# A change to a kernel

A Trainium2 kernel in raw Bass. Each change is traced through the code before it is run; then its result is given, and at the end why.

## The inputs

From the reference program:

~~~python
D_MODEL = 1024
BATCH = 1
SEQ = 512
DEPTH = 1
D_A = 512
HEAD_DIM_A = 128
N_HEADS_A = D_A // HEAD_DIM_A
CHUNK_A = 64
N_HEADS_B = 8
HEAD_DIM_B = 64
D_B = N_HEADS_B * HEAD_DIM_B
IDX_HEADS = 8
IDX_DIM = 64
TOPK_MAX = 256
Q_BLOCK = 128
N_BUCKETS = 32
MAX_DISTANCE = 128
ALPHA = (2 * DEPTH) ** 0.25
BETA = (8 * DEPTH) ** -0.25
LN_EPS = 1e-5
RMS_EPS = 1e-6
SPLITS = [D_A, D_A, D_A, D_A, D_B, D_B, D_B, D_B, IDX_HEADS * IDX_DIM, IDX_DIM, IDX_HEADS, D_MODEL, D_MODEL]
N_IN = sum(SPLITS)
kernel_name = "hgrn2_dsa_gated_hybrid_deepnorm"
_drawn_inputs = setup_inputs
def setup_inputs(seed: int = 0) -> dict:
    key = jax.random.key(seed)
    ks = jax.random.split(key, 12)
    f32 = jnp.float32
    x = jax.random.normal(ks[0], (BATCH, SEQ, D_MODEL), f32)
    w_in = jax.random.normal(ks[1], (DEPTH, D_MODEL, N_IN), f32) * D_MODEL ** -0.5
    b_in = jax.random.normal(ks[2], (DEPTH, N_IN), f32) * 0.02
    w_up_a = jax.random.normal(ks[3], (DEPTH, D_A, D_MODEL), f32) * (D_A ** -0.5) * BETA
    w_up_b = jax.random.normal(ks[4], (DEPTH, D_B, D_MODEL), f32) * (D_B ** -0.5) * BETA
    w_out = jax.random.normal(ks[5], (DEPTH, D_MODEL, D_MODEL), f32) * (D_MODEL ** -0.5) * BETA
    lb_logits = jax.random.normal(ks[6], (DEPTH, D_A), f32) * 0.5
    norm_a_g = 1.0 + 0.02 * jax.random.normal(ks[7], (DEPTH, D_A), f32)
    rel_bias = jax.random.normal(ks[8], (N_BUCKETS, N_HEADS_B), f32) * 0.5
    ln_g = 1.0 + 0.02 * jax.random.normal(ks[9], (DEPTH, D_MODEL), f32)
    ln_b = 0.02 * jax.random.normal(ks[10], (DEPTH, D_MODEL), f32)
    return {"x": x, "w_in": w_in, "b_in": b_in, "w_up_a": w_up_a, "w_up_b": w_up_b, "w_out": w_out,
            "lb_logits": lb_logits, "norm_a_g": norm_a_g, "rel_bias": rel_bias, "ln_g": ln_g, "ln_b": ln_b}
def setup_inputs(seed=0):
    import zlib
    import numpy as np
    out = dict(_drawn_inputs(seed))
    spreads = {}
    factors = {'b_in': 8.0,
     'w_up_b': 2.876,
     'norm_a_g': 8.0,
     'rel_bias': 8.0,
     'ln_g': 2.845,
     'ln_b': 2.92}
    for name, (base, spread) in spreads.items():
        noise = np.random.default_rng([zlib.crc32(name.encode()), seed]).standard_normal(out[name].shape)
        drawn = base * np.exp(spread * noise) if base else spread * noise
        out[name] = __import__('jax').numpy.asarray(drawn.astype(out[name].dtype))
    for name, factor in factors.items():
        out[name] = (out[name] * factor).astype(out[name].dtype)
    return out
~~~

## The kernel

This version passes the check below. Parts that the changes do not touch are left out, as marked.

~~~python
from contextlib import ExitStack
import numpy as np
import concourse.bass as bass
from concourse import mybir
F32 = mybir.dt.float32
F32R = mybir.dt.float32r
I32 = mybir.dt.int32
ALU = mybir.AluOpType
ACT = mybir.ActivationFunctionType
P = 128
D_MODEL, SEQ, DEPTH = 1024, 512, 1
D_A = D_B = 512
HEADS_A, HEADS_B, HEADS_I = 4, 8, 8
TOPK = min(256, SEQ // 4)
BUCKETS, MAX_DISTANCE = 32, 128
ALPHA = (2 * DEPTH) ** 0.25
LN_EPS, RMS_EPS = 1e-5, 1e-6
KT = D_MODEL // P
TB = SEQ // P
UW = 256
QSCALE = 64 ** -0.5
WSCALE = HEADS_I ** -0.5
NEG = -1e30
TAKEN = -3e38
F_FLOOR = -40.0
SEG = 64
NSEG = SEQ // SEG
LEVELS = (64, 32, 16, 8, 4, 2, 1)
UNITS = ["kiwi", "qi0", "qi1", "zb0", "b11", "b21", "zb1", "t1", "za0", "t2", "za1", "t3", "qb0", "t4", "kb0",
         "b22", "qb1", "kb1", "fa0", "fa1", "qa0", "qa1", "ga0", "ga1", "ga2", "ga3",
         "gb0", "gb1", "gb2", "gb3", "up0", "up1", "up2", "up3"]
NMAIN = len(UNITS)
PAIRS = KT // 2
HALF = SEQ // 2
OUT_BLOCKS = ("b11", "b12", "b21", "b22")
OUT_WEIGHTS = ("b11", "b21", "t1", "t2", "b22", "t3", "t4")
VI_BLOCKS = ("b11", "b21", "t1", "t2", "t3", "t4", "b22")
VI_BANK_FREE = {"t1": "b11", "t2": "b21", "t3": "t1", "t4": "t3", "b22": "t2"}
QUARTERS = [2 if n in VI_BLOCKS else 4 for n in UNITS]
STARTS = [sum(QUARTERS[:u]) for u in range(NMAIN + 1)]
NQ = STARTS[NMAIN]
AT = [(u, j) for u in range(NMAIN) for j in range(QUARTERS[u])]
LEAVING = {}
for _u in range(1, NMAIN):
    for _i in range(2):
        LEAVING.setdefault(STARTS[_u] + (_i + 1) * QUARTERS[_u] // 2, []).append((_u, _i))
OUT_ORDER = tuple((n, i) for n in range(len(OUT_WEIGHTS)) for i in range(2))
COLUMNS = {"qa": 0, "fa": 512, "ia": 1024, "za": 1536, "qb": 2048, "kb": 2560, "vb": 3072, "zb": 3584,
           "qi": 4096, "ki": 4608, "wi": 4672, "ga": 4680, "gb": 5704}
WKI = 64 + HEADS_I
W_ROWS = [n for n in UNITS[1:] if n[0] != "t"] + ["b12"] + ["out_" + n for n in OUT_BLOCKS]
NPROJ = [sum(n != "kiwi" and n not in VI_BLOCKS and not n.startswith("up") for n in UNITS[:u]) for u in range(NMAIN + 1)]
DOTS = [(b, h) for b in range(1, TB) for h in range(HEADS_I)]
ITEMS = [(b, 4 * g + h) for g in range(2) for b in range(TB) for h in range(4)]
GROUPS = [(g, b) for g in range(2) for b in range(TB)]
QK0 = len(DOTS)
TREE0 = QK0 + len(ITEMS)
N_CONSTS = 6
T5W = 3 * P
TREE = [("lv", m) for m in range(7)]
NTREE = len(TREE)
EARLY_HI = {22: 67, 23: 71}
LO_FROM = {24: 79}
SLOTS = {21: 2, **{u: (u + 1) % 2 for u in range(22, NMAIN)}}
Q_DOTS = 4 * 3
Q_ITEM = [(50, 61)[i // 16] + 4 * (i % 16 // 2) // 3 for i in range(len(ITEMS))]
Q_ATTEND = [Q_ITEM[4 * (i // 4) + 3] + 3 for i in range(len(ITEMS))]
Q_GROUP = [Q_ATTEND[4 * n + 3] + 1 for n in range(len(GROUPS))]
# ... lines 69 to 83 stand in the diff
X_HI_AT = {13: 0, 25: 1, 26: 2, 27: 3}
X_LO_AT = {15: 0, 26: 1, 28: 2, 30: 3}
ON_POOL = ((), (0, 1), (1,), ())
ROUNDS = TOPK // 8
FIRST = ((0, 1), (1, 2), (2, 4), (4, 6), (6, 8))
WARM = 10
DMA_SCRATCH, CONST_BYTES, ALIGNED = 4096, 128, 6144
FAR_COPIES = [sum(b >= 2 and h % 4 < 2 for b, h in ITEMS[:i + 1]) for i in range(len(ITEMS))]
def topk_rounds():
    plan = {}
    for b, first, per in ((1, 20, 1.25), (2, 31, 1.2), (3, 43, 1.15)):
        for r in range(ROUNDS):
            plan.setdefault(first + int(r / per), []).append((b, r))
    return plan
def hybrid_kernel(nc, x_t, x_tok, w_units, w_kiwi, b_cols, b_ia, b_vb, lb_cols, g_cols, rel_bias,
                  ln_g, ln_b, one_hot, ident, causal, tree_masks, out):
    with ExitStack() as ctx:
        def sb(name, shape, dt=F32, stack=ctx):
            return stack.enter_context(nc.sbuf_tensor(name, shape, dt))
        def sem(name):
            return ctx.enter_context(nc.semaphore(name))
        sb("align", [P, (ALIGNED - DMA_SCRATCH - CONST_BYTES) // 4])
        x_hi, x_lo = (sb(n, [P, KT, SEQ], F32R) for n in ("x_hi", "x_lo"))
        w_raw = sb("w_raw", [P, 2, KT * UW])
        w_parts, x_raw, gate_a, s_hi = [], [], [], []
        for n in ("hi", "lo"):
            with ExitStack() as s:
                w_parts.append(sb(f"w_{n}", [P, 3, KT, UW], F32R, s))
            with ExitStack() as s:
                sb(f"two_slots_{n}", [P, 2 * KT * UW], stack=s)
                with ExitStack() as s2:
                    x_raw.append(sb(f"x_raw_{n}", [P, KT // 2, SEQ], stack=s2))
                with ExitStack() as s2:
                    gate_a.append(sb(f"gate_a_{n}", [P, KT // 2, SEQ], stack=s2))
                if n == "hi":
                    with ExitStack() as s2:
                        q_hi_g0 = sb("q_hi_g0", [P, 4, SEQ], F32R, s2)
                with ExitStack() as s2:
                    s_hi.append(sb(f"s_hi_{n}", [P, 2, 4, HALF], F32R, s2))
            sb(f"over_{n}", [P, 3 * KT * UW])
        w_hi, w_lo = w_parts
        z_a = sb("z_a", [P, HEADS_A, SEQ])
        z_b = sb("z_b", [P, HEADS_B // 2, SEQ])
        U1 = 78 * 1024 + 512
        with ExitStack() as s:
            with ExitStack() as s2:
                k_hi2, k_lo2 = (sb(n, [P, SEQ], F32R, s2) for n in ("k_hi2", "k_lo2"))
            q_lo_01 = sb("q_lo_01", [P, 2, SEQ], F32R, s)
            with ExitStack() as s2:
                relus = sb("relus", [P, 2, SEQ], stack=s2)
            q_lo_23 = sb("q_lo_23", [P, 2, SEQ], F32R, s)
            score = {b: sb(f"score{b}", [P, (b + 1) * P], stack=s) for b in range(1, TB)}
            wi_t = score[TB - 1][64:WKI, :]
            with ExitStack() as s2:
                q_hl = sb("q_hl", [P, HEADS_I, SEQ], F32R, s2)
            with ExitStack() as s2:
                xs_late = sb("xs_late", [P, 4, 4, HALF], F32R, s2)
            q_hi_g1, q_lo_g1 = (sb(n, [P, 4, SEQ], F32R, s) for n in ("q_hi_g1", "q_lo_g1"))
            v_b = sb("v_b", [P, TB, D_B], stack=s)
            with ExitStack() as s2:
                kiwi_raw = sb("kiwi_raw", [P, KT, WKI], stack=s2)
                kiwi_hi, kiwi_lo = (sb(n, [P, KT, WKI], F32R, s2) for n in ("kiwi_hi", "kiwi_lo"))
# ... lines 146 to 191 left out
            mix = sb("mix", [P, 2, SEQ], stack=s)
# ... lines 193 to 222 left out
        lb = sb("lb", [P, 7, HEADS_A])
# ... lines 224 to 235 left out
        out_banks = {"b11": c11_bank, "b21": c11_bank, "t1": c12_bank, "t2": m6_bank, "b22": c12_bank,
                     "t3": c21_bank, "t4": c21_bank}
        vi_banks = {n: out_bank if n in ("b11", "t1", "t3", "t4") else turn_bank for n in VI_BLOCKS}
# ... lines 239 to 242 left out
        x_in = [sem(f"x_in{k}") for k in range(KT)]
# ... lines 244 to 251 left out
        consts_in, table_in, row_out, t5_in = sem("consts_in"), sem("table_in"), sem("row_out"), sem("t5_in")
# ... lines 253 to 259 left out
        lb_step, lb_exp, lb_log, dve_step = (sem(n) for n in ("lb_step", "lb_exp", "lb_log", "dve_step"))
# ... lines 261 to 281 left out
        mix_done, m_hi_done, m_lo_done = (sem(n) for n in ("mix_done", "m_hi_done", "m_lo_done"))
        diag_full, diag_out, far_full, far_copied = (sem(n) for n in ("diag_full", "diag_out", "far_full", "far_copied"))
        s_raw_done, s_hi_done, s_lo_done = sem("s_raw_done"), sem("s_hi_done"), sem("s_lo_done")
# ... lines 285 to 288 left out
        out_hi, out_lo = sem("out_hi"), sem("out_lo")
# ... lines 290 to 299 left out
        def raw(u):
            return kiwi_raw if u == 0 else w_raw[:, u % 2, :].rearrange("p (k n) -> p k n", k=KT)
# ... lines 302 to 354 left out
        def items_at(q):
            return [i for i in range(len(ITEMS)) if Q_ITEM[i] == q]
# ... lines 357 to 376 left out
        def tree_at(q):
            return [(p, n) for p in range(2) for n in range(NTREE) if Q_TREE[p] + TREE_AT[n] == q]
# ... lines 379 to 408 left out
        def out_raw(name):
            if name in ("b22", "t3"):
                u = UNITS.index({"b22": "up2", "t3": "up3"}[name])
                return w_raw[:, u % 2, :].rearrange("p (j n) -> p j n", j=PAIRS)
            return {"b11": z_a, "t1": z_b, "b21": b21_raw, "t2": z_a, "t4": z_b}[name][:]
# ... lines 414 to 431 left out
        def vi_stationary(name, j, i):
            c = slice(i * P, i * P + P)
            if name in ("b11", "b21", "t4"):
                k = {"b11": 0, "b21": PAIRS, "t4": PAIRS}[name] + j
                c = slice(HALF + i * P, HALF + i * P + P) if name == "t4" else c
# ... lines 437 to 458 left out
        def out_stationary(name, j, i):
            c = slice(i * P, i * P + P)
            if name in ("b11", "b21", "t4"):
                odd = {"b11": 0, "b21": 1, "t4": 1}[name]
                c = slice(HALF + i * P, HALF + i * P + P) if name == "t4" else c
                hi, lo = m_part(2 * j + odd)
                return hi[:, c], lo[:, c]
            k = {"t3": 0, "t1": 1, "t2": 2, "b22": 3}[name]
# ... lines 467 to 473 left out
        def level_distance(engine, p, lv):
            h = LEVELS[lv]
            c = groups(flat(cum[:, 2 * p:2 * p + 2, :]), h)
            if h == 1:
                return engine.tensor_tensor(groups(dec[:, lv % 2, :], h)[:, :, 1:2], c[:, :, 1:2], c[:, :, 0:1],
                                            ALU.subtract)
            return engine.tensor_tensor(groups(dec[:, lv % 2, :], h), c,
                                        c[:, :, h - 1:h].broadcast_to([P, 2 * SEQ // (2 * h), 2 * h]), ALU.subtract)
        block = ctx.enter_context(nc.Block())
        @block.sync
        def _(sp):
            def load_half(u, a):
                c = slice(a * KT // 2 * UW, (a + 1) * KT // 2 * UW)
# ... lines 487 to 495 left out
            for k in range(KT):
# ... lines 497 to 500 left out
                if k == 2:
                    sp.dma_start(flat(kiwi_raw[:, KT // 2:KT, :]), w_kiwi[:, KT // 2 * WKI:]).then_inc(kiwi_in[1], 16)
# ... lines 503 to 510 left out
            for u in range(2, NMAIN):
# ... lines 512 to 522 left out
                if u == 3:
                    for dst, src in ((lb[:, 0, :], lb_cols), (g_a[:], g_cols), (causal_sb[:], causal),
                                     (masks_sb[:], tree_masks), (bias_ia[:], b_ia.partition_broadcast(P)),
                                     (bias_vb[:], b_vb.partition_broadcast(P))):
                        sp.dma_start(dst, src).then_inc(consts_in, 16)
                if u == 4:
                    for name in ("t1", "t3", "t2"):
# ... lines 530 to 535 left out
                if UNITS[u] == "up2":
                    load_out("t1")
                if u == 7:
                    begin_sum("t4")
# ... lines 540 to 547 left out
            load_out("t2")
# ... lines 549 to 551 left out
            load_out("t3")
            wait_out_lo(sp, 2, 4)
            load_out("t4")
# ... lines 555 to 564 left out
        def _(pe):
# ... lines 566 to 575 left out
            def quarter_f(u, i, j):
# ... lines 577 to 579 left out
                for k in range(4 * j, 4 * j + 4):
                    if i == 0:
                        wait_piece(u, k)
                    mm = split_product(proj_bank[i][:], w_hi[:, slot(u), k, c], w_lo[:, slot(u), k, c],
                                       x_hi[:, k, :], x_lo[:, k, :], k == 0, k == KT - 1)
                if j == 1:
                    mm.then_inc(part_done, 1)
            def opening():
                def kiwi(k):
                    dst, first, last = kiwi_bank[0:WKI, :], k == 0, k == KT - 1
# ... lines 590 to 596 left out
                def first_qi(i, k):
# ... lines 598 to 606 left out
                    return nc.tensor.matmul(dst, w_lo[:, 1, k, c], x_hi[:, k, :], start=False, stop=(k == KT - 1))
                for k in range(KT // 2):
# ... lines 609 to 611 left out
                for k in range(KT // 2, KT):
                    done = kiwi(k)
                    if k < KT - 1:
                        first_qi(0, k)
                done.then_inc(part_done, 1)
                first_qi(0, KT - 1).then_inc(part_done, 1)
                for k in range(KT // 2, KT):
                    done = first_qi(1, k)
                done.then_inc(part_done, 1)
            def quarter_block(u, i):
# ... lines 622 to 629 left out
                first = name != "t4"
# ... lines 631 to 654 left out
            def quarter_up(u, i, j):
# ... lines 656 to 664 left out
                else:
                    pe.wait_ge(mix_done, fill // 2 - 1)
# ... lines 667 to 710 left out
            def attend(i):
# ... lines 712 to 715 left out
                if h == 0:
                    wait_block_out(pe, ("b21", "t4")[b // 2], b % 2)
                if i == 0:
                    wait_block_out(pe, "t4", 0)
                if n == 1:
                    wait_block_out(pe, "t4", 1)
# ... lines 722 to 851 left out
            for n, i in OUT_ORDER:
                name = OUT_WEIGHTS[n]
                bank, (b_hi, b_lo) = out_banks[name][i], out_weights(n)
                first = name in ("b11", "t1", "t2")
# ... lines 856 to 859 left out
                elif name == "t1":
                    pe.wait_ge(proj_out[i], NPROJ[NMAIN])
                elif name == "t2":
                    pe.wait_ge(mix_done, KT)
                    pe.wait_ge(up_out[1], 2 * KT // 4)
                elif name == "t3":
# ... lines 866 to 870 left out
                for j in range(PAIRS):
                    if i == 0:
                        if name in ("b11", "b21"):
                            pe.wait_ge(m_lo_done, 2 * j + 1 + (name == "b21"))
                        elif name == "t1":
# ... lines 876 to 885 left out
        def _(act):
# ... lines 887 to 900 left out
            def leave_bank(u, i):
# ... lines 902 to 927 left out
                elif kind in ("zb", "za"):
                    n = (0 if kind == "zb" else HEADS_B // 2) + 2 * int(name[2]) + i
                    if n == 0:
                        act.wait_ge(x_lo_done, KT)
# ... lines 932 to 977 left out
            def forget(p, n):
# ... lines 979 to 982 left out
                if n == 0:
                    if p == 0:
                        act.wait_ge(lb_step, 4)
                        nc.scalar.activation(lb[:, 6, :], lb[:, 5, :], ACT.Ln, bias=1.0, scale=-1.0).then_inc(lb_log, 1)
# ... lines 987 to 991 left out
                elif n == 3:
                    act.wait_ge(lb_log, 1)
                    for a in range(2):
                        c = slice(a * SEQ, a * SEQ + SEQ)
                        nc.scalar.activation(d[:, 1, c], d[:, 1, c], ACT.Ln, bias=1.0,
                                             scale=lb[:, 5, 2 * p + a:2 * p + a + 1]).then_inc(f_act, 1)
                else:
                    for a in range(2):
                        nc.scalar.activation(k_a[:, 2 * p + a, :], log_sig[:, 1, a * SEQ:a * SEQ + SEQ], ACT.Exp,
                                             bias=lb[:, 6, 2 * p + a:2 * p + a + 1]).then_inc(k_done, 1)
# ... lines 1002 to 1088 left out
            def round_merged(m):
                act.wait_ge(mix_done, m + 1)
# ... lines 1091 to 1180 left out
            act.dma_start(flat(kiwi_raw[:, 0:KT // 2, :]), w_kiwi[:, 0:KT // 2 * WKI]).then_inc(kiwi_in[0], 16)
            for k in range(KT):
# ... lines 1183 to 1191 left out
            for q in range(NQ):
# ... lines 1193 to 1209 left out
                if q == 109:
                    nc.scalar.preload_act_table_set("natural_log_exp_and_others")
                if q == Q_ITEM[0] - 2:
                    nc.scalar.preload_act_table_set("natural_log_exp_and_others")
                    act.wait_ge(lb_step, 1)
                    nc.scalar.activation(lb[:, 2, :], lb[:, 1, :], ACT.Exp).then_inc(lb_exp, 1)
                side(q)
                if q == Q_MERGE - 1:
                    nc.scalar.preload_act_table_set("sigmoid_and_others")
                if Q_MERGE <= q < Q_MERGE + 4:
                    j = q - Q_MERGE
                    act.wait_ge(branch_a, HEADS_A)
                    if j == 0:
                        wait_proj_out(act, "gb1", 0)
                        wait_proj_out(act, "gb1", 1)
                        act.wait_ge(log_full, TREE0 + 2 * NTREE)
                        for n in range(2):
                            nc.scalar.activation(flat(g_b_0[:, 2 * n:2 * n + 2, :]), flat(gate_b_early[n]),
                                                 ACT.Sigmoid).then_inc(gate_a_done, 1)
                        act.wait_ge(gate_a_done, 2)
                    z = z_a if j < 2 else z_b
                    nc.scalar.activation(flat(o_hi[:, 2 * j:2 * j + 2, :]), flat(z[:, 2 * j % 4:2 * j % 4 + 2, :]),
                                         ACT.Copy).then_inc(o_hi_done, 1)
                if Q_MERGE + 4 <= q < Q_MERGE + 8:
                    j = q - Q_MERGE - 4
                    if q == Q_MERGE + 4:
                        wait_proj_out(act, "ga3", 0)
                        wait_proj_out(act, "ga3", 1)
                    g = flat(gate_tiles(2 * j, 2))
                    nc.scalar.activation(g, g, ACT.Sigmoid).then_inc(gate_a_done, 1)
                m = merged_at(q)
                if m is not None:
                    round_merged(m)
                    if m % 2:
                        round_sums(m // 2)
            split_out_hi(3, 0)
            split_out_hi(3, 1)
            round_merged(KT - 1)
            keep_first(0)
            keep_first(1)
            round_sums(PAIRS - 1)
            for n in (4, 5, 6):
                for half in range(2):
                    split_out_hi(n, half)
            for i in range(2):
                move_u(i)
            for t in range(TB):
                root(t)
                if ON_POOL[t]:
                    shift(t)
                for half in ON_POOL[t]:
                    scale_rows(t, half)
        @block.vector
        def _(dve):
            steps = [0]
            def link(ins):
                steps[0] += 1
                ins.then_inc(dve_step, 1)
                dve.wait_ge(dve_step, steps[0])
            def split_x(k):
# ... lines 1270 to 1277 stand in the diff
                nc.vector.tensor_tensor(lb[:, 4, :], lb[:, 2, :], lb[:, 3, :], ALU.mult).then_inc(lb_step, 1)
                dve.wait_ge(lb_step, 3)
                nc.vector.tensor_tensor(lb[:, 5, :], lb[:, 4, :], lb[:, 4, :], ALU.subtract).then_inc(lb_step, 1)
                dve.wait_ge(lb_step, 4)
            def turn_t5(h):
                dve.wait_ge(t5_in, 16)
                src = t5_turned[:, h:h + 4, 2 * P - 1:2 * P]
                nc.vector.tensor_copy(t5[:, h:h + 4, :], strided(src, [[2 * P, 4], [-1, 2 * P]])).then_inc(t5_done, 1)
            def leave_bank(u, i):
                name = UNITS[u]
                kind = name[:2]
                if name == "kiwi" and i == 0:
                    dve.wait_ge(k_hi_done, 1)
                    dve.wait_ge(wi_done, 1)
                    nc.vector.scalar_tensor_tensor(out=k_lo2[0:64, :], in0=kiwi_bank[0:64, :],
                                                   scalar=bias[0:64, 2 * u:2 * u + 1], in1=k_hi2[0:64, :].bitcast(F32),
                                                   op0=ALU.add, op1=ALU.subtract).then_inc(kiwi_out, 1)
                    dve.wait_ge(kiwi_out, 1)
                    nc.vector.tensor_copy(k_lo2[64:P, :], k_lo2[0:64, :]).then_inc(k_twice, 1)
                    nc.vector.tensor_copy(k_hi2[64:P, :], k_hi2[0:64, :]).then_inc(k_twice, 1)
                elif kind == "qi":
                    c = 2 * u + i
                    for h in (4 * int(name[2]) + 2 * i, 4 * int(name[2]) + 2 * i + 1):
                        dve.wait_ge(q_hi_done, h + 1)
                        ins = nc.vector.scalar_tensor_tensor(
                            out=q_hl[rows(h + 1), h, :], in0=proj_bank[i][rows(h), :], scalar=bias[rows(h), c:c + 1],
                            in1=q_hl[rows(h), h, :].bitcast(F32), op0=ALU.add, op1=ALU.subtract)
                    ins.then_inc(proj_out[i], 1)
                elif kind in ("qb", "kb"):
                    c, tile = 2 * u + i, 2 * int(name[2]) + i
                    hi_before = 4 * (2 * (tile // 2) + (kind == "kb")) + 2 * i
                    if name == "qb0" and i == 1:
                        dve.wait_ge(relu_used, len(DOTS))
                    for e in range(2):
                        h = 2 * tile + e
                        dve.wait_ge(qk_hi_done, hi_before + e + 1)
                        hi = (q_hi if kind == "qb" else k_hl)(h)[rows(h), :]
                        lo = q_lo(h)[rows(h), :] if kind == "qb" else k_hl(h)[rows(h + 1), :]
                        ins = nc.vector.scalar_tensor_tensor(out=lo, in0=proj_bank[i][rows(h), :],
                                                             scalar=bias[rows(h), c:c + 1], in1=hi.bitcast(F32),
                                                             op0=ALU.add, op1=ALU.subtract)
                    ins.then_inc(proj_out[i], 1)
                elif name in VI_BLOCKS:
                    dve.wait_ge(part_done, parts(u, i))
                    leave_block(name, i)
                elif kind in ("zb", "za"):
                    n = (0 if kind == "zb" else HEADS_B // 2) + 2 * int(name[2]) + i
                    dve.wait_ge(z_sig, n + 1)
                    nc.vector.scalar_tensor_tensor(out=z_part(n), in0=proj_bank[i][:],
                                                   scalar=bias[:, 2 * u + i:2 * u + i + 1], in1=gate_tiles(n, 1)[:, 0, :],
                                                   op0=ALU.add, op1=ALU.mult).then_inc(proj_out[i], 1)
            def leave_block(name, i):
                bank, v_low, a_up = vi_banks[name][i][:], v_b[:, 2 + i, :], v_a[:, i, :]
                if name == "b11":
                    ins = nc.vector.tensor_tensor(v_low, bank, bias_vb[:], ALU.add)
                elif name == "b21":
                    wait_block_out(dve, "b11", i)
                    ins = nc.vector.tensor_tensor(v_b[:, i, :], bank, v_low, ALU.add)
                elif name == "t1":
                    dve.wait_ge(row_out, 16)
                    ins = nc.vector.tensor_tensor(a_up, bank, bias_ia[:], ALU.add)
                elif name == "t2":
                    ins = nc.vector.tensor_tensor(v_low, bank, v_low, ALU.add)
                elif name == "t3":
                    ins = nc.vector.tensor_tensor(v_a[:, 2 + i, :], a_up, bank, ALU.subtract)
                elif name == "t4":
# ... lines 1344 to 1347 left out
                if name == "t2":
                    wait_block_out(dve, "t2", i)
                    link(nc.vector.tensor_tensor(a_up, a_up, v_low, ALU.subtract))
            def sum_x(n):
# ... lines 1352 to 1354 left out
                first, second, op = ((a21, a22, ALU.subtract), (xs_raw[:, 0], a11, ALU.subtract),
                                     (a11, a21, ALU.subtract), (a12, xs_raw[:, 1], ALU.add))[n]
                nc.vector.tensor_tensor(xs_raw[:, n], first, second, op).then_inc(s_raw_done, 1)
            def x_sum_lo(n):
                dve.wait_ge(s_hi_done, n + 1)
                nc.vector.tensor_tensor(xs_lo(n), xs_raw[:, n], xs_hi(n).bitcast(F32),
                                        ALU.subtract).then_inc(s_lo_done, 1)
# ... lines 1362 to 1366 left out
            def add_score(i):
# ... lines 1368 to 1371 left out
                if i == 0:
                    dve.wait_ge(w_idx_done, 1)
                    dve.wait_ge(consts_in, 16 * N_CONSTS)
# ... lines 1375 to 1427 left out
            def forget(p, n):
# ... lines 1429 to 1439 left out
                elif n == 1:
                    dve.wait_ge(f_act, 5 * p + 2)
                    nc.vector.scalar_tensor_tensor(out=log_sig, in0=f, scalar=0.0, in1=d[:, 0, :], op0=ALU.min,
                                                   op1=ALU.subtract).then_inc(f_dve, 1)
                    dve.wait_ge(f_dve, 4 * p + 3)
                    nc.vector.tensor_tensor(logs[:, 1, :], log_sig, f, ALU.subtract).then_inc(f_dve, 1)
# ... lines 1446 to 1479 left out
            def end_distance(p):
# ... lines 1481 to 1485 left out
                nc.vector.tensor_tensor(flat(k_l[:]).rearrange("p (s t) -> p s t", t=SEG),
                                        c[:, :, SEG - 1:SEG].broadcast_to([P, 2 * NSEG, SEG]), c,
                                        ALU.subtract).then_inc(dist_end, 1)
# ... lines 1489 to 1533 left out
            def square_lo(h):
                dve.wait_ge(sq_done, h + 1)
                dve.wait_ge(sq_hi_done, h + 1)
                nc.vector.tensor_tensor(sq_lo[:, h % 2, :], square[:, h % 2, :], sq_hi[:, h % 2, :].bitcast(F32),
                                        ALU.subtract).then_inc(sq_lo_done, 1)
            def gate_branch_a(h):
                dve.wait_ge(rms_done, h + 1)
                for name in ("za0", "za1"):
                    wait_proj_out(dve, name, 0)
                    wait_proj_out(dve, name, 1)
                root = square[:, h % 2, :]
                nc.vector.tensor_tensor(root, out_bank[h % 2][:], root, ALU.mult).then_inc(out_out[h % 2], 1)
                dve.wait_ge(out_out[h % 2], len(GROUPS) // 2 + h // 2 + 1)
                nc.vector.scalar_tensor_tensor(out=z_a[:, h, :], in0=root, scalar=g_a[:, h:h + 1], in1=z_a[:, h, :],
                                               op0=ALU.mult, op1=ALU.mult).then_inc(branch_a, 1)
            def split_first(j):
                dve.wait_ge(first_hi_done, j + 1)
                k = slice(*FIRST[j])
                nc.vector.tensor_tensor(w_lo[:, 1, k, :], raw(1)[:, k, :], w_hi[:, 1, k, :].bitcast(F32),
                                        ALU.subtract).then_inc(first_lo_done, 1)
            def split_lo(u, j):
                wait_hi(dve, u, j)
                k = slice(2 * j, 2 * j + 2)
                done = lo_dve if u else kiwi_lo_done
                nc.vector.tensor_tensor(split_target(u, kiwi_lo, x_lo, w_lo)[:, k, :], raw(u)[:, k, :],
                                        split_target(u, kiwi_hi, x_hi, w_hi)[:, k, :].bitcast(F32),
                                        ALU.subtract).then_inc(done, 1)
            def round_kiwi(a):
                dve.wait_ge(kiwi_in[a], 16)
                k = slice(a * KT // 2, (a + 1) * KT // 2)
                nc.vector.tensor_copy(kiwi_hi[:, k, :], kiwi_raw[:, k, :]).then_inc(kiwi_hi_done, 1)
            def low_parts(q):
                for u in LO_DVE:
                    if not UNITS[u].startswith("up"):
                        for piece in {1: (0,), 2: (1, 2, 3)}.get(q - LO_FROM.get(u, hi_quarter(u)), ()):
                            split_lo(u, piece)
            def low_parts_up(q):
                for u in LO_DVE:
                    if UNITS[u].startswith("up"):
                        for piece in {1: (0, 1), 2: (2, 3)}.get(q - hi_quarter(u), ()):
                            split_lo(u, piece)
            def split_branches(j):
                z = z_a if j < 2 else z_b
                dve.wait_ge(branch_a, HEADS_A)
                dve.wait_ge(o_hi_done, j + 1)
                nc.vector.tensor_tensor(flat(o_lo[:, 2 * j:2 * j + 2, :]), flat(z[:, 2 * j % 4:2 * j % 4 + 2, :]),
                                        flat(o_hi[:, 2 * j:2 * j + 2, :]).bitcast(F32),
                                        ALU.subtract).then_inc(o_lo_done, 1)
            def merge(m):
                u = UNITS.index(f"up{m // 2}")
                dve.wait_ge(part_done, parts(u, m % 2))
                dve.wait_ge(gate_a_done, 3 + m // 2)
                wait_proj_out(dve, f"gb{m // 2}", m % 2)
                if m >= 2:
                    dve.wait_ge(m_hi_done, m - 1)
                    dve.wait_ge(m_lo_done, m - 1)
                fa, fb = 2 * m % 4, (2 * m + 1) % 4
                mx, gb = mix[:, m % 2, :], g_b(m)
                a_gated = up_bank[fa][:]
                nc.vector.tensor_tensor(a_gated, a_gated, gate_tiles(m, 1)[:, 0, :], ALU.mult).then_inc(a_done, 1)
                nc.vector.tensor_tensor(gb, up_bank[fb][:], gb, ALU.mult).then_inc(up_out[fb], 1)
# ... lines 1595 to 1600 stand in the diff
                                        ALU.subtract).then_inc(m_lo_done, 1)
            def sum_rows(j):
                if j:
                    dve.wait_ge(s_hi_done, X_SUMS + j)
                    dve.wait_ge(s_lo_done, X_SUMS + j)
                else:
                    wait_out_lo(dve, 1, 4)
                even, odd = mix[:, 0, :], mix[:, 1, :]
                n = X_SUMS + 3 * j
                nc.vector.tensor_tensor(s_raw[:, 0:2, :], even.rearrange("p (i t) -> p i t", i=2), mix[:, :, HALF:],
                                        ALU.subtract).then_inc(s_raw_done, 1)
                dve.wait_ge(s_raw_done, n + 1)
                nc.vector.tensor_tensor(s_raw[:, 2, :], s_raw[:, 1, :], even[:, 0:HALF],
                                        ALU.subtract).then_inc(s_raw_done, 1)
                dve.wait_ge(s_raw_done, n + 2)
                nc.vector.tensor_tensor(s_raw[:, 3, :], odd[:, 0:HALF], s_raw[:, 2, :],
                                        ALU.add).then_inc(s_raw_done, 1)
            def sum_rows_lo(j):
                dve.wait_ge(s_hi_done, X_SUMS + j + 1)
                nc.vector.tensor_tensor(s_part(s_lo, j), s_raw[:], s_part(s_hi, j).bitcast(F32),
                                        ALU.subtract).then_inc(s_lo_done, 1)
            def row_stats(t, half):
                link(nc.vector.bn_stats(stats[:, t, half, :], row_source(t, half)))
            def aggregate(t):
                nc.vector.bn_aggr(aggr[:, t, :], stats[:, t, :, :].rearrange("p a b -> p (a b)")).then_inc(y_aggr, 1)
            def with_residual(dst, t, half, other):
                c = slice(half * 512, half * 512 + 512)
                return nc.vector.scalar_tensor_tensor(out=dst, in0=y_sb[:, t, c], scalar=ALPHA, in1=other,
                                                      op0=ALU.mult, op1=ALU.add)
            def rows_11(i):
                wait_y_full(dve, "b21", i)
                dve.wait_ge(res_in[i], 16)
                link(with_residual(c11_bank[i][:], i, 0, c11_bank[i][:]))
                row_stats(i, 0)
            def early_rows(i):
                wait_y_full(dve, "t1", i)
                dve.wait_ge(res_in[2 + i], 16)
                link(with_residual(y_sb[:, 2 + i, 512:], 2 + i, 1, c12_bank[i][:]))
                with_residual(c12_bank[i][:], i, 1, c12_bank[i][:]).then_inc(early_12, 1)
            def rows_12(i):
                wait_y_full(dve, "t2", i)
                dve.wait_ge(first_kept, i + 1)
                nc.vector.tensor_tensor(u_sum[:, i, :], m6_bank[i][:], first_sum[:, i, :], ALU.add).then_inc(u_done, 1)
                dve.wait_ge(u_done, i + 1)
                dve.wait_ge(early_12, i + 1)
                nc.vector.tensor_tensor(c12_bank[i][:], c12_bank[i][:], u_sum[:, i, :], ALU.subtract).then_inc(pre_12, 1)
            def rows_22(i):
                t = 2 + i
                wait_y_full(dve, "t3", i)
                link(nc.vector.tensor_tensor(m6_bank[i][:], y_sb[:, t, 512:], c21_bank[i][:], ALU.subtract))
                with_residual(c21_bank[i][:], t, 0, c21_bank[i][:]).then_inc(pre_21, 1)
                row_stats(t, 1)
            def normalise_half(t, half):
                c = slice(half * 512, half * 512 + 512)
                y = row_source(t, half)
                dve.wait_ge(y_aggr, t + 1)
                link(nc.vector.scalar_tensor_tensor(out=y, in0=y, scalar=aggr[:, t, 0:1],
                                                    in1=ln_gb[:, 0, c], op0=ALU.subtract, op1=ALU.mult))
                dve.wait_ge(ln_rstd, t + 1)
                nc.vector.scalar_tensor_tensor(out=y_sb[:, t, c], in0=y, scalar=rstd[:, t, 1:2], in1=ln_gb[:, 1, c],
                                               op0=ALU.mult, op1=ALU.add).then_inc(y_done[half in ON_POOL[t]], 1)
            def normalise(t):
                for half in range(2):
                    if half not in ON_POOL[t]:
                        normalise_half(t, half)
            def side(q):
                for u, i in leaving(q):
                    leave_bank(u, i)
                if q == 7:
                    leave_bank(0, 0)
# ... lines 1671 to 1673 left out
                for i in items_at(q - 2):
                    move_probs(i)
                for n in groups_at(q):
                    gate_group(n)
                for i in items_at(q):
                    logits(i)
                planned = rounds.get(q, [])
                for b, r in planned[:1]:
                    topk_round(b, r)
                for i in items_at(q)[::2]:
                    invert_sums(i)
                for b, r in planned[1:]:
                    topk_round(b, r)
                if q < Q_TREE[0]:
                    low_parts(q)
                for p in range(2):
                    if q in (Q_PREP[p], Q_PREP[p] + 1, Q_PREP[p] + 2):
                        forget(p, q - Q_PREP[p])
                    if q == Q_NEAR[p] - (2, 1)[p]:
                        end_distance(p)
                    if q == Q_TREE[p] - (2, 1)[p]:
                        distance(p, 1)
                        distance(p, 2)
                    if q == Q_NEAR[p]:
                        near_products(p)
                for p in range(2):
                    at = q - Q_TREE[p]
                    if at in (0, 1):
                        level_products(p, at + 1)
                    if at == 1:
                        distance(p, 4)
                    if at in (3, 4, 5):
                        level_products(p, at + 1)
                    if at == 3:
                        distance(p, 6)
                if q >= Q_TREE[0]:
                    low_parts(q)
                for p in range(2):
                    if q == Q_TREE[p] + DIAG_AT:
                        diagonal_place(p)
                for p, n in tree_at(q):
                    tree_place(p, n)
                for p in range(2):
                    at = q - Q_TREE[p]
                    if at == 0:
                        distance(p, 3)
                    if at == 2:
                        level_products(p, 3)
                        distance(p, 5)
                    if at == 5:
                        far_products_128(p)
                    if at == 6:
                        far_products_256(p)
                for h in range(HEADS_A):
                    if q == Q_TREE[h // 2] + 9:
                        square_lo(h)
                    if q == Q_TREE[h // 2] + 10:
                        gate_branch_a(h)
                if Q_MERGE <= q < Q_MERGE + 4:
                    split_branches(q - Q_MERGE)
# ... lines 1734 to 1745 stand in the diff
                if k % 2 == 0:
                    split_lo(0, k // 2)
                split_x(k)
                for j in first_piece(k):
                    split_first(j)
            dve.wait_ge(early_in, 32)
            for q in range(NQ):
                side(q)
                if q in X_SUM_AT:
                    sum_x(X_SUM_AT[q])
                if q in X_LO_AT:
# ... lines 1757 to 1763 stand in the diff
                if q == 10:
                    dve.wait_ge(wi_turned, 1)
                    nc.vector.tensor_scalar(table[:], turn_bank[0][0:HEADS_B, P:P + T5W], 1 / QSCALE, None,
                                            ALU.mult).then_inc(table_done, 1)
                if q in (Q_ITEM[0] - 12, Q_ITEM[0] - 10):
# ... lines 1769 to 1774 stand in the diff
            rows_11(1)
            early_rows(0)
            early_rows(1)
            rows_12(0)
            rows_12(1)
            for t in range(2):
                wait_y_full(dve, "b22", t)
                row_stats(t, 1)
                aggregate(t)
                if t == 0:
                    normalise(0)
            rows_22(0)
            rows_22(1)
            normalise(1)
            for t in (2, 3):
                wait_y_full(dve, "t4", t - 2)
                row_stats(t, 0)
                aggregate(t)
                normalise(t)
        @block.gpsimd
        def _(pool):
            nc.gpsimd.memset(ones_sb[:], 1.0 / P)
            nc.gpsimd.memset(eps[:, 0:1], RMS_EPS)
            nc.gpsimd.memset(eps[:, 1:2], LN_EPS).then_inc(pool_set, 1)
            def split_lo(u, j):
                if slot(u) == 2 and j == 0:
                    for i in range(2):
                        wait_proj_out(pool, "za1", i)
                wait_hi(pool, u, j)
                k = slice(2 * j, 2 * j + 2)
                nc.gpsimd.tensor_tensor(split_target(u, kiwi_lo, x_lo, w_lo)[:, k, :], raw(u)[:, k, :],
                                        split_target(u, kiwi_hi, x_hi, w_hi)[:, k, :].bitcast(F32),
                                        ALU.subtract).then_inc(lo_done, 1)
            def bias_and_penalty(i):
                b, h = ITEMS[i]
                if i == 0:
                    pool.wait_ge(consts_in, 16 * N_CONSTS)
                if h % 4 == 0:
                    pool.wait_ge(t5_done, h // 4 + 1)
                if h == 0 and b:
                    pool.wait_ge(pen_done, b)
                if i >= 2:
                    wait_log_out(pool, QK0 + i - 2)
                n = (b + 1) * P
                if b >= 2 and h % 4 < 2:
                    nc.gpsimd.tensor_copy(logit[:, i % 2, 0:n - 2 * P], pen[b][:, 0:n - 2 * P]).then_inc(logit_far, 1)
                band = min(n, 2 * P)
                nc.gpsimd.tensor_tensor(logit[:, i % 2, n - band:n], t5[:, h, 2 * P - band:],
                                        pen[b][:, n - band:] if b else causal_sb[:], ALU.add).then_inc(logit_pre, 1)
            def make_reset():
                pool.wait_ge(log_full, QK0 + len(ITEMS))
                nc.gpsimd.memset(far_f[:], 1.0).then_inc(reset_set, 1)
                nc.gpsimd.memset(reset[:], 1.0).then_inc(reset_set, 1)
                pool.wait_ge(reset_set, 2)
                nc.gpsimd.memset(reset[:, 0:SEQ:SEG], 0.0).then_inc(reset_set, 1)
            def far_factors(p):
                pool.wait_ge(seg_decay, 5 * (p + 1))
                for n, (dst, x, y) in enumerate(((far_f[:, 2, :, 1:2], far_f[:, 2, :, 2:3], far_g[:, :, 2:3]),
                                                 (far_f[:, 3, :, 2:3], far_f[:, 3, :, 1:2], far_g[:, :, 5:6]),
                                                 (far_f[:, 2, :, 0:1], far_f[:, 2, :, 1:2], far_g[:, :, 1:2]),
# ... lines 1835 to 1845 left out
            def side(q):
# ... lines 1847 to 1851 left out
                if q == Q_ITEM[0] - 1:
# ... lines 1853 to 1864 left out
            def split_out_lo(n, piece):
# ... lines 1866 to 1868 left out
                nc.gpsimd.tensor_tensor(lo, out_raw(name)[:, piece, :], hi.bitcast(F32), ALU.subtract).then_inc(out_lo, 1)
# ... lines 1870 to 1889 left out
            for q in range(NQ):
# ... lines 1891 to 1896 left out
                if q in Q_SUMS:
                    add_block(Q_SUMS[q])
# ... lines 1899 to 1921 left out
def kernel(**inputs):
# ... lines 1923 to 1926 left out
    def unit(rows_by_tile):
        return rows_by_tile.reshape(KT, P, -1).transpose(1, 0, 2).reshape(P, -1)
# ... lines 1929 to 1948 left out
    arrays = {
        "x_t": x.reshape(SEQ, KT, P).transpose(2, 1, 0), "x_tok": x.reshape(TB, P, D_MODEL),
# ... lines 1951 to 1966 left out
~~~

## The check

Each version is built for the chip and then run in the instruction-level simulator with its race detector on. The run must end, and the outputs must be finite and agree with the reference within bounds. A version can fail by a data race, a semaphore race, a deadlock, NaN or inf, wrong values, a read of memory that it has not written, or a refusal by the build. The simulator fills memory that was never written with NaN and refuses most reads of bytes that still belong to an earlier tile.

## Change 1, to the kernel above

~~~diff
--- before.py
+++ after.py
@@ -69,15 +69,16 @@
 Q_PREP = (70, 74)
 Q_NEAR = (78, 87)
 Q_TREE = (79, 89)
-TREE_AT = (1, 2, 2, 4, 4, 7, 7)
+TREE_AT = (1, 2, 2, 4, 4, 6, 7)
 DIAG_AT, FAR_AT = 1, 7
 Q_MERGE = Q_TREE[1] + 11
+Q_LB, Q_LB_END = 24, 58
 LO_DVE = (*range(UNITS.index("ga0"), UNITS.index("up0")), *(UNITS.index(f"up{i}") for i in range(1, 4)))
 OUT_HI_AT = {107: ((0, 0), (0, 1)), 108: ((1, 0),), 109: ((1, 1),), 118: ((2, 0), (2, 1))}
 OUT_LO_AT = {107: 0, 108: 1, 118: 2}
 OUT_SUMS = {"t1": ("b12", "b11"), "t2": ("b22", "t1"), "t3": ("b12", "b22"), "t4": ("b21", "t2")}
 VI_SUMS_AT = {12: "t1", 16: "t3", 20: "t2", 27: "t4"}
-Q_SUMS = {75: "t1", 78: "t3", 81: "t2", 86: "t4"}
+Q_SUMS = {75: "t1", 78: "t3", 81: "t2", 92: "t4"}
 X_SUMS = 4
 X_OF = {"t1": 0, "t2": 1, "t3": 2, "b22": 3}
 X_SUM_AT = {8: 0, 9: 1, 10: 2, 11: 3}
@@ -1270,8 +1271,10 @@
                 dve.wait_ge(x_hi_done, k + 1)
                 nc.vector.tensor_tensor(x_lo[:, k, :], x_tile(k), x_hi[:, k, :].bitcast(F32),
                                         ALU.subtract).then_inc(x_lo_done, 1)
+            def lower_bound_begin():
+                dve.wait_ge(consts_in, 16 * N_CONSTS)
+                nc.vector.tensor_tensor(lb[:, 1, :], lb[:, 0, :], lb[:, 0, :], ALU.subtract).then_inc(lb_step, 1)
             def lower_bound():
-                nc.vector.tensor_tensor(lb[:, 1, :], lb[:, 0, :], lb[:, 0, :], ALU.subtract).then_inc(lb_step, 1)
                 dve.wait_ge(lb_exp, 1)
                 nc.vector.reciprocal(lb[:, 3, :], lb[:, 2, :]).then_inc(lb_step, 1)
                 dve.wait_ge(lb_step, 2)
@@ -1595,6 +1598,7 @@
                 dve.wait_ge(a_done, m + 1)
                 dve.wait_ge(up_out[fb], m // 2 + 1)
                 nc.vector.tensor_tensor(mx, a_gated, gb, ALU.add).then_inc(mix_done, 1)
+            def merge_lo(m):
                 dve.wait_ge(m_hi_done, m + 1)
                 hi, lo = m_part(m)
                 nc.vector.tensor_tensor(lo, mix[:, m % 2, m_columns(m)], hi.bitcast(F32),
@@ -1734,12 +1738,12 @@
                 m = merged_at(q)
                 if m is not None:
                     merge(m)
-                low_parts_up(q)
-                if m is not None:
                     if m % 2:
                         sum_rows(m // 2)
                     elif m:
                         sum_rows_lo(m // 2 - 1)
+                    merge_lo(m)
+                low_parts_up(q)
             for k in range(KT):
                 if k % 4 == 0:
                     round_kiwi(k // 4)
@@ -1757,7 +1761,9 @@
                     x_sum_lo(X_LO_AT[q])
                 if q == 14:
                     link(nc.vector.tensor_tensor(bias_ia[:], bias_ia[:], bias_vb[:], ALU.add))
-                if q == Q_ITEM[0] - 1:
+                if q == Q_LB:
+                    lower_bound_begin()
+                if q == Q_LB_END:
                     lower_bound()
                 if q == 8:
                     scale_w()
@@ -1769,6 +1775,7 @@
                     turn_t5(0 if q == Q_ITEM[0] - 12 else 4)
             merge(KT - 1)
             sum_rows(PAIRS - 1)
+            merge_lo(KT - 1)
             sum_rows_lo(PAIRS - 1)
             dve.wait_ge(ln_in, 32)
             rows_11(0)
~~~

### Trace

1. Hunks in order.
 - Constants: `TREE_AT[5]` goes 7 to 6; `Q_LB = 24` and `Q_LB_END = 58` are new; `Q_SUMS` moves "t4" from 86 to 92.
 - `lower_bound`: its first subtract moves to `lower_bound_begin`, with a wait on `consts_in` (`lb[:, 1]`, `lb_step`).
 - `merge`: its low-part tail becomes `merge_lo` (`mix`, `m_hi_done`, `m_lo_done`).
 - `side`: the order becomes merge, `sum_rows` or `sum_rows_lo`, `merge_lo`, `low_parts_up`.
 - Main loop: `lower_bound_begin` at q 24, `lower_bound` at q 58 instead of 49.
 - Tail: `merge(7)`, `sum_rows(3)`, `merge_lo(7)`, `sum_rows_lo(3)`.

2. `TREE_AT`. For p = 0, `Q_TREE[0]` is 79, so item 5 now falls at q 85 and item 6 at 86. For p = 1 they are at 95 and 96. `tree_at` still yields items in ascending n, and p = 0 ends at 86 before p = 1 starts at 90, so index order is kept. Does the level 5 product exist by then? `if at in (3, 4, 5): level_products(p, at + 1)` makes level 5 at `at == 4`, two quarters earlier. On VectorE, `tree_place` at 6 now precedes `far_products_256`. The PE side of the tree is left out, so its exact position cannot be traced; the printed order raises nothing.

3. `Q_SUMS`. The keys are now 75, 78, 81 and 92, still distinct and in the same order t1, t3, t2, t4. Pool calls `add_block("t4")` at 92. The SP load is `load_out("t4")` after the loop over units and after `wait_out_lo(sp, 2, 4)`, whose pool work is at q 118. The bodies of `add_block` and the SP store are left out, so whether an SP wait for this sum precedes a unit load needed before q 92 cannot be decided. Nothing printed closes such a cycle.

4. The `lb` chain. VectorE at q 24 waits `consts_in` for 16 * 6 = 96. SP issues exactly six DMAs with 16 each at `u == 3`, so 96 is the full count and `lb[:, 0]` has landed. The subtract raises `lb_step` to 1. ScalarE at `Q_ITEM[0] - 2` = 48 waits `lb_step` 1, writes `lb[:, 2]`, raises `lb_exp`. VectorE at q 58 waits `lb_exp` 1, takes the reciprocal (`lb_step` 2), waits 2, multiplies (3), waits 3, subtracts (4), waits 4. ScalarE's first reader waits `lb_step` 4 in `forget(0, 0)`, with `Q_PREP[0]` = 70. No cycle exists: the q 48 exponential needs only the q 24 subtract. Each value is met by one increment. This part closes.

5. Can the delayed `merge_lo` let `mix` be overwritten? For m = 2, `merge` waits `m_hi_done` 1 and `m_lo_done` 1, which means high and low of m = 0 are finished before `mix[:, 0, :]` is written. For m = 7 the waits are 6, covering merges 0 to 5. `merge_lo(m)` runs once for every m, in order, so the counts are met. Closed by `dve.wait_ge(m_lo_done, m - 1)`.

6. Does the new order stall? For odd m, `sum_rows(j)` waits `s_hi_done` and `s_lo_done` at 4 + j. For j = 1 these come from ScalarE's `round_sums(0)` after m = 1 and from `sum_rows_lo(0)` at m = 2. Both precede m = 3. For j = 0 the wait is `wait_out_lo(dve, 1, 4)`, fed by pool at q 108. `merge_lo(m)` waits `m_hi_done` m + 1; ScalarE's `round_merged(m)` comes before `round_sums(m // 2)`, and its first wait is `mix_done` m + 1, which `merge` supplies. No cycle shows in the printed lines, although the rest of `round_merged` is left out.

7. Which wait orders `sum_rows` after the write of `mix`? The last instruction of `merge(m)` is now `nc.vector.tensor_tensor(mx, a_gated, gb, ALU.add).then_inc(mix_done, 1)`. In the earlier version, `dve.wait_ge(m_hi_done, m + 1)` followed at once. Since ScalarE raises that count only after `act.wait_ge(mix_done, m + 1)`, the wait proved the `mix` write complete. That wait has moved into `merge_lo`, which is now called after `sum_rows`.

8. By hand for m = 1: `merge(1)` writes `mix[:, 1, :]` and will raise `mix_done` to 2. Next comes `sum_rows(0)`: `wait_out_lo(dve, 1, 4)` concerns pool's weight splits only. Then `nc.vector.tensor_tensor(s_raw[:, 0:2, :], even..., mix[:, :, HALF:], ALU.subtract)` reads `mix[:, 1, 256:512]`, the tail just written. No wait reaches `mix_done` 2.
 For m = 3 (j = 1): the waits are `s_hi_done` 5 and `s_lo_done` 5. Both stem from sums of merges 0 and 1, raised by work that needs at most `mix_done` 2 or 3. `mix_done` 4 is not implied.
 For m = 7 in the tail: `merge(KT - 1)` then `sum_rows(PAIRS - 1)`, with waits at 7 that derive from merges up to 5. `mix_done` 8 is not implied either.

9. Could VectorE's in-order queue close this? The Trainium skill's VectorE page says the DRAIN does not make a same-engine read-after-write safe, and reports a following instruction reading the tail of a just-written tile stale. The kernel follows that rule elsewhere: `dve.wait_ge(up_out[fb], m // 2 + 1)` stands before the add that makes `mix`, and `sum_rows` waits `s_raw_done` between its own steps. The suspicion stays open: the write and read of `mix` odd are unordered.

10. Even m: `merge(2)` is followed by `sum_rows_lo(0)`, which reads `s_raw` and the high sums after `s_hi_done` 5, not `mix`. Then `merge_lo(2)` waits `m_hi_done` 3 before reading `mix`. Sound. The even plane in `sum_rows(0)` was covered by `merge_lo(0)`'s wait on `m_hi_done` 1. Only the odd plane is exposed, at m = 1, 3, 5 and 7.

11. Weighing: the missing wait holds on every schedule at each odd m, and the race detector should meet it at the first `sum_rows(0)`. The unseen parts of the tree and of the t4 sum carry some risk of another failure, but no printed line supports one. The forecast is a data race on `mix[:, 1, HALF:]` between the add in `merge(1)` and the first subtract of `sum_rows(0)`.

Verdict before the run: it fails with a data race (chance of passing: 4 in 100).

### Result

The version failed with a data race.

~~~text
RaceCondition: Single-core race (core 0)
READ(mix) without proper synchronization with prior op WRITE(mix) which is DVE instruction #470, but this READ is only synchronized with DVE instructions through #469.
Prior Instruction I-5063 : DVE TensorTensor wait:S[up_out3]>=1 out=[dt.float32@mix_set+512:[[1024, 128], [1, 512]]] in=[dt.float32@bank4_set:[[512, 128], [1, 512]], dt.float32@g_b_0_set+512:[[2048, 128], [1, 512]]] op=AluOpType.add  update:S[mix_done]++1
Current Instruction I-5065 : DVE TensorTensor wait:S[out_lo]>=8 out=[dt.float32@s_raw_set:[[1024, 128], [1, 512]]] in=[dt.float32@mix_set:[[1024, 128], [1, 512]], dt.float32@mix_set+256:[[1024, 128], [512, 2], [1, 256]]] op=AluOpType.subtract  update:S[s_raw_done]++1
~~~

## Trying a fix

Steps 7 and 8 found it: DVE #470, the add into `mix[:, 1, :]` in `merge(1)`, is read by the `sum_rows(0)` subtract, which waits only `out_lo` 8. The repair supplies `mix_done` 2 * j + 2 inside `sum_rows`, covering all four odd merges.

~~~diff
--- before.py
+++ after.py
@@ -1605,4 +1605,5 @@
                                         ALU.subtract).then_inc(m_lo_done, 1)
             def sum_rows(j):
+                dve.wait_ge(mix_done, 2 * j + 2)
                 if j:
                     dve.wait_ge(s_hi_done, X_SUMS + j)
~~~

`sum_rows(j)` follows `merge(2 * j + 1)`, whose add raises `mix_done` to exactly 2 * j + 2, so the wait ends and orders the whole odd plane before the subtract, tail call included. It needs only work already issued, so it adds no cycle. The remaining risk is a fault hidden by this one: the left-out bodies behind the moved t4 sum, the earlier tree item and the later `low_parts_up`. Earlier quarters already ran up to this message, which lowers that risk. Chance of passing: 88 in 100.

The patched version passed the check.

The run confirms that the race on `mix` is gone and that no other fault shows with every hunk in place (the patched version was not run on a chip). The wait cures the fault. It holds `sum_rows` only for the add just issued, keeps the whole change, and gives up no overlap that was safe. The tree item and the moved t4 sum passed with the rest, but no run tested either alone.

## Why change 1 failed

The deciding rule is that VectorE program order does not make a read after a write safe; the Trainium skill's VectorE page states it. Before the change, the wait on `m_hi_done` inside `merge` protected the read by way of ScalarE.

Harm on a chip is unclear. The page measured stale reads at a tile's tail in the very next op, but this subtract reads 256 columns of plane 0 before it reaches plane 1.

The trace in hindsight. Steps 7 and 8 decided it: they name the wait that left and the exact pair of instructions, and both hold. Steps 2 and 3 rested on left-out lines (the PE tree, `add_block`, the SP store) and left doubts open. The patched version keeps both of those edits and passes, so the simulator raises nothing there. Step 6 also relied on the unseen rest of `round_merged`, and that order likewise stands in the patched version.

To carry over. When a producer's tail is split off and called later, list the waits that move with it, and check whether an instruction now placed between relied on one of them, even indirectly through another engine, to know a same-engine VectorE write complete.
